# A change to a kernel

A Trainium2 kernel in Tile for eight cores. Each change is traced through the code before it is run; then its result is given, and at the end why.

## The inputs

From the reference program:

~~~python
D_MODEL = 1024
BATCH = 1
SEQ = 256
DEPTH = 2
N_MIXERS = 2
N_RG_LAYERS = (DEPTH + 1) // 2
N_AT_LAYERS = DEPTH // 2
NORM_EPS = 1e-6
LRU_WIDTH = D_MODEL
LRU_N_BLOCKS = 4
LRU_BLOCK_W = LRU_WIDTH // LRU_N_BLOCKS
CONV_WIDTH = 4
LRU_C = 8.0
A_MIN, A_MAX = 0.9, 0.999
ATT_WIDTH = D_MODEL
N_HEADS = 8
HEAD_DIM = ATT_WIDTH // N_HEADS
ROT_DIM = HEAD_DIM // 4
ROPE_THETA = 500000.0
MOBA_BLOCK = 256
MOBA_TOPK = 3
Q_CHUNK = 16
kernel_name = "hybrid_rglru_moba_gated"
_drawn_inputs = setup_float32
def setup_float32(seed: int = 0) -> dict:
    key = jax.random.key(0)
    ks = jax.random.split(key, 20)
    na, nb = N_RG_LAYERS, N_AT_LAYERS
    f32 = jnp.float32
    def nrm(k, shape, fan_in):
        return jax.random.normal(k, shape, f32) * (fan_in ** -0.5)
    a_c = jax.random.uniform(ks[9], (na, LRU_WIDTH), f32, A_MIN, A_MAX)
    a0 = a_c ** (1.0 / LRU_C)
    lam = jnp.log(a0) - jnp.log1p(-a0)
    return {
        "x": jax.random.normal(ks[0], (BATCH, SEQ, D_MODEL), f32),
        "rg_norm": 1.0 + 0.02 * jax.random.normal(ks[1], (na, D_MODEL), f32),
        "rg_w_in": nrm(ks[2], (na, D_MODEL, 2 * LRU_WIDTH), D_MODEL),
        "rg_conv_w": nrm(ks[3], (na, CONV_WIDTH, LRU_WIDTH), CONV_WIDTH),
        "rg_conv_b": 0.01 * jax.random.normal(ks[4], (na, LRU_WIDTH), f32),
        "rg_w_rgate": nrm(ks[5], (na, LRU_N_BLOCKS, LRU_BLOCK_W, LRU_BLOCK_W), LRU_BLOCK_W),
        "rg_b_rgate": 0.01 * jax.random.normal(ks[6], (na, LRU_N_BLOCKS, LRU_BLOCK_W), f32),
        "rg_w_igate": nrm(ks[7], (na, LRU_N_BLOCKS, LRU_BLOCK_W, LRU_BLOCK_W), LRU_BLOCK_W),
        "rg_b_igate": 0.01 * jax.random.normal(ks[8], (na, LRU_N_BLOCKS, LRU_BLOCK_W), f32),
        "rg_lambda": lam,
        "rg_w_out": nrm(ks[10], (na, LRU_WIDTH, D_MODEL), LRU_WIDTH),
        "at_norm": 1.0 + 0.02 * jax.random.normal(ks[11], (nb, D_MODEL), f32),
        "at_w_in": nrm(ks[12], (nb, D_MODEL, 4 * ATT_WIDTH), D_MODEL),
        "at_w_out": nrm(ks[13], (nb, ATT_WIDTH, D_MODEL), ATT_WIDTH),
        "final_norm": 1.0 + 0.02 * jax.random.normal(ks[14], (D_MODEL,), f32),
    }
def setup_float32(seed=0):
    import zlib
    import numpy as np
    out = dict(_drawn_inputs(seed))
    spreads = {}
    factors = {'rg_norm': 6.063,
     'rg_b_rgate': 8.0,
     'rg_b_igate': 8.0,
     'at_norm': 8.0,
     'final_norm': 2.879}
    for name, (base, spread) in spreads.items():
        noise = np.random.default_rng([zlib.crc32(name.encode()), seed]).standard_normal(out[name].shape)
        drawn = base * np.exp(spread * noise) if base else spread * noise
        out[name] = __import__('jax').numpy.asarray(drawn.astype(out[name].dtype))
    for name, factor in factors.items():
        out[name] = (out[name] * factor).astype(out[name].dtype)
    return out
def setup_inputs():
    return {k: jnp.asarray(v).astype(jnp.bfloat16) for k, v in setup_float32(0).items()}
~~~

## The kernel

This version passes the check below.

~~~python
import contextlib
import math
import numpy as np
import concourse.bass as bass
from concourse import mybir
AF = mybir.ActivationFunctionType
OP = mybir.AluOpType
AX = mybir.AxisListType
BF = mybir.dt.bfloat16
F32 = mybir.dt.float32
HF = mybir.dt.float16
ALL8 = ("core_a", "core_b", "hbm")
PAIR = ("core_a", "core_b")
def input_shard_spec():
    return {
        "rg_conv_w": (None, None, PAIR),
        "rg_conv_b": (None, PAIR),
        "rg_w_rgate": (None, PAIR, None, "hbm"),
        "rg_b_rgate": (None, PAIR, "hbm"),
        "rg_w_igate": (None, PAIR, None, "hbm"),
        "rg_b_igate": (None, PAIR, "hbm"),
        "rg_lambda": (None, ALL8),
        "rg_w_out": (None, None, ALL8),
        "at_norm": (None, ALL8),
        "at_w_out": (None, None, ALL8),
        "final_norm": (ALL8,),
    }
def rope_tables():
    pos = np.arange(256, dtype=np.float32)
    inv = np.float32(500000.0) ** (-np.arange(0, 32, 2, dtype=np.float32) / np.float32(32))
    ang = (pos[:, None] * inv[None, :]).astype(np.float32)
    c, s = np.cos(ang).T, np.sin(ang).T
    t = np.zeros((32, 512), np.float16)
    t[0:16, 0:256] = c
    t[16:32, 0:256] = c
    t[0:16, 256:512] = s
    t[16:32, 256:512] = s
    return t
def kernel(tc, ins, outs):
    nc = tc.nc
    out = outs[0]
    x = ins["x"]
    EPS = 1e-6
    ET = mybir.EngineType
    V, S, G, T = nc.vector, nc.scalar, nc.gpsimd, nc.tensor
    rope_d = nc.inline_tensor(rope_tables(), name="rope_tab")
    NLE = "natural_log_exp_and_others"
    EXPS = "exp_and_others"
    with (
        tc.sbuf_pool(name="sb", bufs=1) as sb,
        tc.psum_pool(name="ps", bufs=1) as pp,
        tc.manual_schedule(engines={ET.PE, ET.Activation, ET.DVE, ET.SP, ET.Pool}),
    ):
        def st(shape, dt, name):
            return sb.tile(shape, dt, name=name)
        def pt(shape, dt, name, bank):
            return pp.tile(shape, dt, name=name, tag=f"bank{bank}")
        zw = st([128, 512], BF, "zw")
        V.memset(zw[:], 0.0)
        win = ins["rg_w_in"][0].rearrange("(p k) c -> p k c", k=8)
        wa_src = ins["at_w_in"][0].rearrange("(k p) c -> p k c", p=128)
        xr = [st([128, 1024], BF, f"xr{t}") for t in range(2)]
        nc.sync.dma_start(out=xr[0][:], in_=x[0, 0:128])
        S.dma_start(out=xr[1][:], in_=x[0, 128:256])
        S.preload_act_table_set(NLE)
        lamc, brow, gatc = st([128, 1], BF, "lamc"), st([1, 256], BF, "brow"), st([128, 1], BF, "gatc")
        S.dma_start(out=lamc[:], in_=ins["rg_lambda"][0].unsqueeze(1))
        S.dma_start(out=brow[:, 0:128], in_=ins["rg_b_rgate"][0])
        S.dma_start(out=brow[:, 128:256], in_=ins["rg_b_igate"][0])
        onesb = st([128, 128], BF, "onesb")
        G.memset(onesb[:], 1.0)
        ident = st([128, 128], BF, "ident")
        G.affine_select(ident[:], onesb[:], pattern=[[-1, 128]], compare_op=OP.is_equal, fill=0.0, base=0, channel_multiplier=1)
        prmA = st([5, 256], BF, "prmA")
        gx = st([128, 8], BF, "gx")
        G.dma_start(out=gx[:], in_=ins["rg_norm"][0].rearrange("(p k) -> p k", k=8))
        G.dma_start(out=prmA[0:4, :], in_=ins["rg_conv_w"][0])
        G.dma_start(out=prmA[4:5, :], in_=ins["rg_conv_b"][:, :])
        def pair(shape, dt, name):
            return [st(shape, dt, f"{name}{t}") for t in range(2)]
        y = [st([128, 64], HF, f"y{i}") for i in range(4)]
        ye = pair([128, 8, 128], HF, "ye")
        x1g = [st([128, 64], HF, f"x1g{i}") for i in range(4)]
        x1e = pair([128, 8, 128], HF, "x1e")
        s1, s1e = st([128, 2], F32, "s1"), st([128, 8, 2], F32, "s1e")
        og, oe = pair([128, 128], HF, "og"), pair([128, 8, 128], HF, "oe")
        fin, fine = [pair([128, 64], BF, f"fin{t}") for t in range(2)], pair([128, 8, 128], BF, "fine")
        s3, s3e = pair([128, 2], F32, "s3"), pair([128, 8, 2], F32, "s3e")
        gfin = st([128, 128], BF, "gfin")
        shared = [b[:] for b in (*ye, *x1e, s1e, *oe, *fine, *s3e)]
        coll = contextlib.ExitStack()
        cc = coll.enter_context(tc.collective(replica_groups=[list(range(8))], shared_outs=shared, sems=15))
        onesf = st([128, 128], F32, "onesf")
        G.memset(onesf[:], 1.0)
        identf = st([128, 128], F32, "identf")
        G.affine_select(identf[:], onesf[:], pattern=[[-1, 128]], compare_op=OP.is_equal, fill=0.0, base=0, channel_multiplier=1)
        epst = st([128, 1], F32, "epst")
        G.memset(epst[:], EPS)
        xb = st([128, 2, 259], HF, "xb")
        G.memset(xb[:, :, 0:3], 0.0)
        pid = nc.sync.partition_id()
        wxb = [st([128, 4, 256], BF, f"wxb{h}") for h in range(2)]
        for h in range(2):
            nc.sync.dma_start(out=wxb[h][:], in_=win[:, 4 * h:4 * h + 4, bass.ds((pid // 2) * 256, 256)])
        wg = st([128, 8, 128], BF, "wg")
        nc.sync.dma_start(out=wg[:], in_=win[:, :, bass.ds(pid * 128 + 1024, 128)])
        wri = st([128, 2, 256], BF, "wri")
        nc.sync.dma_start(out=wri[:, :, 0:128], in_=ins["rg_w_rgate"][0, 0].rearrange("(j p) e -> p j e", p=128))
        nc.sync.dma_start(out=wri[:, :, 128:256], in_=ins["rg_w_igate"][0, 0].rearrange("(j p) e -> p j e", p=128))
        wo1 = st([128, 8, 128], BF, "wo1")
        nc.sync.dma_start(out=wo1[:], in_=ins["rg_w_out"][0].rearrange("(k p) d -> p k d", p=128))
        xc = st([128, 2, 128], BF, "xc")
        nc.sync.dma_start(out=xc[:], in_=x[0].rearrange("(t p) d -> p t d", p=128)[:, :, bass.ds(pid * 128, 128)])
        nc.sync.dma_start(out=gatc[:], in_=ins["at_norm"][0].unsqueeze(1))
        wa = [st([128, 8, 128], BF, f"wa{j}") for j in range(4)]
        wo2 = st([128, 8, 128], BF, "wo2")
        for j in (1, 0):
            nc.sync.dma_start(out=wa[j][:], in_=wa_src[:, :, bass.ds(pid * 128 + 1024 * j, 128)])
        ropet = st([32, 512], HF, "rope")
        nc.sync.dma_start(out=ropet[:], in_=rope_d[:, :])
        nc.sync.dma_start(out=wa[3][:], in_=wa_src[:, :, bass.ds(pid * 128 + 1024 * 3, 128)])
        def warm(n, w=None, bank=7):
            dps = pt([128, 512], F32, "warm", bank)
            for _ in range(n):
                T.matmul(dps[:], zw[:, 0:128] if w is None else w, zw[:], start=True, stop=True)
        warm(5)
        xT = st([128, 8, 256], HF, "xT")
        ssq = st([128, 2], F32, "ssq")
        scr = [st([128, 1024], BF, f"scr{t}") for t in range(2)]
        xps = [pt([128, 2, 256], BF, f"xTp{b}", (4, 0, 1, 7)[b]) for b in range(4)]
        def xslot(k):
            return xps[k // 2][:, k % 2, :]
        for k in range(8):
            T.transpose(xslot(k)[:, 0:128], xr[0][:, k::8], ident[:])
        gxf = st([128, 8], F32, "gxf")
        V.scalar_tensor_tensor(scr[0][:], xr[0][:], 1.0, xr[0][:], OP.mult, OP.mult, accum_out=ssq[:, 0:1])
        V.tensor_copy(gxf[:], gx[:])
        for k in range(8):
            T.transpose(xslot(k)[:, 128:256], xr[1][:, k::8], ident[:])
        S.activation(scr[1][:], xr[1][:], AF.Square, accum_out=ssq[:, 1:2])
        lnms = st([128, 2], F32, "lnms")
        rst1 = st([128, 2], F32, "rst1")
        S.activation(lnms[:], ssq[:], AF.Ln, bias=epst[:], scale=1.0 / 1024)
        pps = pt([128, 16], BF, "prmp", 6)
        T.transpose(pps[:, 0:5], prmA[:, 0:128], ident[0:5, 0:5])
        T.transpose(pps[:, 6:11], prmA[:, 128:256], ident[0:5, 0:5])
        prm = st([128, 2, 6], F32, "prm")
        r1hl = st([128, 2, 2], BF, "r1hl")
        def xcopy(k):
            if k < 6:
                V.tensor_scalar(xT[:, k, :], xslot(k), gxf[:, k:k + 1], None, OP.mult)
            else:
                S.activation(xT[:, k, :], xslot(k), AF.Copy, scale=gxf[:, k:k + 1])
        for k in range(3):
            xcopy(k)
        V.tensor_copy(prm[:, 0, 0:5], pps[:, 0:5])
        V.tensor_copy(prm[:, 1, 0:5], pps[:, 6:11])
        S.activation(rst1[:], lnms[:], AF.Exp, scale=-0.5)
        S.activation(r1hl[:, 0, :], lnms[:], AF.Exp, scale=-0.5)
        xcopy(6)
        xcopy(7)
        xcopy(3)
        V.tensor_tensor(r1hl[:, 1, :], rst1[:], r1hl[:, 0, :], OP.subtract)
        xcopy(4)
        xcopy(5)
        lamf, gatf_ = st([128, 1], F32, "lamf"), st([128, 1], F32, "gatf")
        V.tensor_copy(lamf[:], lamc[:])
        lam = lamf[:]
        l4 = st([128, 4], F32, "l4")
        V.tensor_scalar(l4[:, 0:1], lam, -1.0, None, OP.mult)
        V.tensor_tensor(l4[:, 0:1], l4[:, 0:1], lam, OP.min)
        dgc = st([128, 2, 4, 128], HF, "dgc")
        for j in range(2):
            for tap in range(4):
                G.affine_select(dgc[:, j, tap, :], prm[:, j, tap:tap + 1].broadcast_to([128, 128]), pattern=[[-1, 128]], compare_op=OP.is_equal, fill=0.0, base=0, channel_multiplier=1)
        rbp = pt([128, 256], F32, "rB1p", 5)
        rB1 = st([128, 256], F32, "rB1")
        xbp = [pt([128, 256], F32, f"xbp{j}", 2 + j) for j in range(2)]
        def in_mm(k, start=False, stop=False, js=(0, 1)):
            for j in js:
                T.matmul(xbp[j][:], wxb[k // 4][:, k % 4, j * 128:(j + 1) * 128], xT[:, k, :], start=start, stop=stop)
        for k in (0, 1, 2, 3):
            in_mm(k, start=(k == 0))
        for t in range(2):
            for h in range(2):
                T.matmul(rbp[:, t * 128:(t + 1) * 128], r1hl[:, h, t:t + 1].broadcast_to([128, 128]), ident[:], start=(h == 0), stop=(h == 1))
        S.activation(rB1[:], rbp[:], AF.Copy)
        for j in range(2):
            for k in (6, 4, 7, 5):
                in_mm(k, stop=(k == 5), js=(j,))
        gps = pt([128, 256], F32, "gps", 6)
        def g_mm(k):
            T.matmul(gps[:], wg[:, k, :], xT[:, k, :], start=(k == 0), stop=(k == 7))
        gp = [pt([128, 256], F32, f"gate{gi}", (4, 7)[gi]) for gi in range(2)]
        for gi in range(2):
            T.matmul(gp[gi][:], brow[0:1, gi * 128:(gi + 1) * 128], onesb[0:1, :].unsqueeze(1).broadcast_to([1, 2, 128]), start=True, stop=False)
        S.activation(l4[:, 1:2], l4[:, 0:1], AF.Exp)
        S.activation(l4[:, 2:3], l4[:, 1:2], AF.Ln, bias=1.0)
        S.preload_act_table_set(EXPS)
        for j in range(2):
            V.tensor_tensor(xb[:, j, 3:259], xbp[j][:], rB1[:], OP.mult)
        cl = st([128, 2], F32, "cl")
        V.scalar_tensor_tensor(l4[:, 3:4], lam, 0.0, l4[:, 2:3], OP.min, OP.subtract)
        V.tensor_scalar(cl[:, 0:1], l4[:, 3:4], 4.0, None, OP.mult)
        cvp = [pt([128, 256], F32, f"cvp{j}", j) for j in range(2)]
        xcv = st([128, 2, 256], HF, "xcv")
        for j in range(2):
            for tap in range(4):
                T.matmul(cvp[j][:], dgc[:, j, tap, :], xb[:, j, tap:tap + 256], start=(tap == 0), stop=(tap == 3))
        V.tensor_scalar(xcv[:, 0, :], cvp[0][:], prm[:, 0, 4:5], None, OP.add)
        V.tensor_scalar(xcv[:, 1, :], cvp[1][:], prm[:, 1, 4:5], None, OP.add)
        hv = V.partition_id() % 2
        mask = st([128, 128], BF, "mask")
        zeros = st([128, 128], F32, "zeros")
        G.memset(zeros[:], 0.0)
        G.affine_select(mask[:], zeros[:], pattern=[[-1, 128]], compare_op=OP.is_ge, fill=-1e30, base=0, channel_multiplier=1)
        mask2 = st([128, 256], BF, "mask2")
        G.memset(mask2[:, 0:128], 0.0)
        G.affine_select(mask2[:, 128:256], zeros[:], pattern=[[1, 128]], compare_op=OP.is_ge, fill=-1e30, base=0, channel_multiplier=-1)
        rotm = st([128, 128], HF, "rotm")
        G.memset(rotm[:], 0.0)
        G.memset(zeros[0:32, 0:16], -1.0)
        G.affine_select(rotm[0:32, 0:16], zeros[0:32, 0:16], pattern=[[-1, 16]], compare_op=OP.is_equal, fill=0.0, base=-16, channel_multiplier=1)
        G.affine_select(rotm[0:32, 16:32], onesf[0:32, 0:16], pattern=[[-1, 16]], compare_op=OP.is_equal, fill=0.0, base=0, channel_multiplier=1)
        sA, snk1, snq1 = st([128, 2, 128], HF, "sA"), st([128, 128], HF, "snk1"), st([128, 128], HF, "snq1")
        for b in (sA, snk1, snq1):
            G.memset(b[:], 0.0)
        def gate_mm(gi, j):
            T.matmul(gp[gi][:], wri[:, j, gi * 128:(gi + 1) * 128], xcv[:, j, :], start=False, stop=(j == 1))
        for k in (0, 1, 2):
            g_mm(k)
        gate_mm(0, 0)
        gate_mm(1, 0)
        g_mm(3)
        gate_mm(0, 1)
        gate_mm(1, 1)
        for k in (4, 5, 6, 7):
            g_mm(k)
        tr = st([128, 256], F32, "tr")
        S.activation(tr[:], gp[0][:], AF.Tanh, scale=0.5)
        ti = st([128, 256], F32, "ti")
        S.activation(ti[:], gp[1][:], AF.Tanh, scale=0.5)
        a = st([128, 256], F32, "a")
        S.activation(a[:], tr[:], AF.Exp, bias=cl[:, 0:1], scale=cl[:, 0:1])
        gs = st([128, 256], F32, "gs")
        V.scalar_tensor_tensor(gs[:], gps[:], 0.25, rB1[:], OP.mult, OP.mult)
        tg = st([128, 256], F32, "tg")
        S.activation(tg[:], gs[:], AF.Tanh, scale=2.0)
        S.preload_act_table_set("sqrt_and_others")
        V.tensor_scalar(a[:], a[:], 1.0, None, OP.min)
        a2 = st([128, 256], F32, "a2")
        V.tensor_tensor(a2[:], a[:], a[:], OP.mult)
        mu = st([128, 256], F32, "mu")
        for c in (slice(0, 128), slice(128, 256)):
            S.activation(mu[:, c], a2[:, c], AF.Sqrt, bias=1.0, scale=-1.0)
        S.preload_act_table_set(NLE)
        xi = st([128, 256], F32, "xi")
        V.scalar_tensor_tensor(xi[:], ti[:], 1.0, xcv[:, bass.ds(hv, 1), :].rearrange("p o s -> p (o s)"), OP.add, OP.mult)
        sg = st([128, 256], F32, "sg")
        V.scalar_tensor_tensor(sg[:], tg[:], 1.0, gs[:], OP.add, OP.mult)
        fB = st([128, 256], F32, "fB")
        V.tensor_scalar(fB[:], rB1[:], 1.0, None, OP.min)
        fr, f2n = st([128, 2], F32, "fr"), st([128, 2], F32, "f2n")
        V.tensor_scalar(fr[:], rst1[:], 1.0, None, OP.min)
        V.scalar_tensor_tensor(f2n[:], fr[:], 1.0 / 1024, fr[:], OP.mult, OP.mult)
        V.tensor_copy(gatf_[:], gatc[:])
        gatf = gatf_[:]
        u = st([128, 256], F32, "u")
        V.tensor_tensor(u[:, 0:128], xi[:, 0:128], mu[:, 0:128], OP.mult)
        G.tensor_tensor(u[:, 128:256], xi[:, 128:256], mu[:, 128:256], OP.mult)
        nsem = [0]
        def xchg(dst, src):
            i = nsem[0]
            nsem[0] += 1
            inc = cc.remote_dma_broadcast_einops(dst, src[:], remote_sem=cc.sems[i], repeat="R p f -> S p R f")
            cc.wait_inc(cc.sems[i], inc, acquire=[dst])
        hs = st([128, 256], F32, "hscan")
        def scan(i):
            c = slice(i * 128, (i + 1) * 128)
            V.tensor_tensor_scan(hs[:, c], a[:, c], u[:, c], hs[:, 127:128] if i else 0.0, OP.mult, OP.add)
        def gate_y(i):
            c = slice(i * 64, (i + 1) * 64)
            V.tensor_tensor(y[i][:], hs[:, c], sg[:, c], OP.mult)
            xchg(ye[i // 2][:, :, (i % 2) * 64:(i % 2) * 64 + 64], y[i])
        scan(0)
        gate_y(0)
        gate_y(1)
        scan(1)
        gate_y(2)
        gate_y(3)
        x1p = [pt([128, 64], F32, f"x1p{i}", (0, 1, 3, 5)[i]) for i in range(4)]
        for i in range(4):
            T.matmul(x1p[i][:], xc[:, i // 2, :], ident[:, (i % 2) * 64:(i % 2) * 64 + 64], start=True, stop=False)
        warm(14)
        sq = pair([128, 128], BF, "sq")
        sqp = pt([128, 2], F32, "sqp", 6)
        for i in range(4):
            for r in range(8):
                T.matmul(x1p[i][:], wo1[:, r, :], ye[i // 2][:, r, (i % 2) * 64:(i % 2) * 64 + 64], start=False, stop=(r == 7))
            V.scalar_tensor_tensor(x1g[i][:], x1p[i][:], gatf, fB[:, i * 64:i * 64 + 64], OP.mult, OP.mult)
            S.activation(sq[i // 2][:, (i % 2) * 64:(i % 2) * 64 + 64], x1p[i][:], AF.Square)
            xchg(x1e[i // 2][:, :, (i % 2) * 64:(i % 2) * 64 + 64], x1g[i])
        kq0 = pt([128, 2, 128], F32, "kq0", 1)
        k1p, q1p = pt([128, 128], F32, "k1p", 3), pt([128, 128], F32, "q1p", 4)
        def proj(dst, w, i):
            for r in range(8):
                T.matmul(dst, wa[w][:, r, :], x1e[i // 2][:, r, (i % 2) * 64:(i % 2) * 64 + 64], start=(r == 0), stop=(r == 7))
        proj(kq0[:, 1, 0:64], 1, 0)
        for t in range(2):
            T.matmul(sqp[:, t:t + 1], sq[t][:], onesb[:, 0:1], start=True, stop=True)
        proj(kq0[:, 0, 0:64], 0, 0)
        V.scalar_tensor_tensor(s1[:], sqp[:], 128.0 * EPS, f2n[:], OP.add, OP.mult)
        xchg(s1e[:], s1)
        V.memset(wa[2][:, 0, 0:1], 0.0)
        nc.sync.dma_start(out=wa[2][:], in_=wa_src[:, :, bass.ds(pid * 128 + 1024 * 2, 128)])
        V.memset(wo2[:, 0, 0:1], 0.0)
        nc.sync.dma_start(out=wo2[:], in_=ins["at_w_out"][0].rearrange("(k p) d -> p k d", p=128))
        nc.sync.dma_start(out=gfin[:], in_=ins["final_norm"][:].unsqueeze(0).broadcast_to([128, 128]))
        kqs0 = st([128, 2, 128], HF, "kqs0")
        k1s, q1s = st([128, 128], HF, "k1s"), st([128, 128], HF, "q1s")
        kqn = st([128, 4, 128], HF, "kqn")
        rp0 = pt([128, 2, 128], F32, "rp0", 5)
        rpk1, rpq1 = pt([128, 128], F32, "rpk1", 2), pt([128, 128], F32, "rpq1", 3)
        g2p = [pt([128, 128], F32, f"g2p{t}", t) for t in range(2)]
        rb2p = [pt([128, 128], F32, f"rB2p{t}", (6, 7)[t]) for t in range(2)]
        ssq2, ln2, rst2f = (st([128, 2], F32, n) for n in ("ssq2", "ln2", "rst2f"))
        rB2 = pair([128, 128], F32, "rB2")
        rhl = st([128, 2, 2], BF, "rhl")
        vp = [None, None]
        gs2, e2, sg2 = (pair([128, 128], F32, n) for n in ("gs2", "e2", "sg2"))
        vs = st([128, 2, 128], HF, "vs")
        C4 = 128.0 ** -0.25
        def g2_mm(t, r0, r1):
            for r in range(r0, r1):
                T.matmul(g2p[t][:], wa[3][:, r, :], x1e[t][:, r, :], start=(r == 0), stop=(r == 7))
        def v_mm(t, r0=0, r1=8):
            if r0 == 0:
                vp[t] = pt([128, 128], F32, f"vp{t}", (6, 3)[t])
            for r in range(r0, r1):
                T.matmul(vp[t][:], x1e[t][:, r, :], wa[2][:, r, :], start=(r == 0), stop=(r == 7))
        def v_out(t):
            S.activation(vs[:, t, :], vp[t][:], AF.Copy, scale=rst2f[:, t:t + 1])
        def rope(part, kq, sn, t, n):
            c, d = slice(t * 128, (t + 1) * 128), slice(256 + t * 128, 256 + (t + 1) * 128)
            cos, sin = ropet[:, c], ropet[:, d]
            if n == 2:
                cos, sin = (a_.unsqueeze(1).broadcast_to([32, 2, 128]) for a_ in (cos, sin))
            V.tensor_tensor((sn if part else kq)[0:32], kq[0:32], sin if part else cos, OP.mult)
        def rope_mm(dst, kq, sn):
            T.matmul(dst[:], ident[:], kq[:], start=True, stop=False)
            T.matmul(dst[:], rotm[:], sn[:], start=False, stop=True)
        def gate_in(t):
            V.tensor_tensor(gs2[t][:], g2p[t][:], rB2[t][:], OP.mult)
        def gate_e(t, n):
            if n == 0:
                S.activation(e2[t][:], gs2[t][:], AF.Exp, scale=-1.0)
            elif n == 1:
                S.activation(e2[t][:], e2[t][:], AF.Ln, bias=1.0)
            else:
                S.activation(e2[t][:], e2[t][:], AF.Exp, scale=-1.0)
        def gate_out(t):
            V.tensor_tensor(sg2[t][:], gs2[t][:], e2[t][:], OP.mult)
        nm = pair([128, 1], HF, "nm")
        scp = [pt([128, 128 * (t + 1)], F32, f"sc{t}", (5, 4)[t]) for t in range(2)]
        stp = [pt([128, t + 1, 128], F32, f"st{t}", (7, 2)[t]) for t in range(2)]
        pT = [st([128, t + 1, 128], HF, f"pT{t}") for t in range(2)]
        rsp, op_ = [None, None], [None, None]
        def score_mm(t):
            n = 128 * (t + 1)
            q = kqn[:, 3 * t, :]
            T.matmul(scp[t][:], q, kqn[:, 1:2 + t, :], start=True, stop=False)
            T.matmul(scp[t][:, n - 128:n], ident[:], mask[:], start=False, stop=True)
        def scoreT_mm(t):
            n = 128 * (t + 1)
            q = kqn[:, 3 * t, :]
            T.matmul(stp[t][:], ident[:], mask2[:, 256 - n:256], start=True, stop=False)
            for b in range(t + 1):
                T.matmul(stp[t][:, b, :], kqn[:, 1 + b, :], q, start=False, stop=False)
        def row_max(t):
            V.tensor_reduce(nm[t][:], scp[t][:], AX.X, OP.max, negate=True)
        def max_mm(t):
            i_ = ident[:].unsqueeze(1).broadcast_to([128, t + 1, 128])
            T.matmul(stp[t][:], nm[t][:].broadcast_to([128, 128]), i_, start=False, stop=True)
        def prob_exp(t):
            S.activation(pT[t][:], stp[t][:], AF.Exp)
        rs_col = [None, None]
        rsi = pair([128, 1], BF, "rsi")
        def rs_mm(t):
            rs_col[t] = pt([128, 1], F32, f"rsc{t}", t)
            for b in range(t + 1):
                T.matmul(rs_col[t][:], pT[t][:, b, :], onesb[:, 0:1], start=(b == 0), stop=(b == t))
            with nc.allow_low_precision(reason="reciprocal rounded once to bf16"):
                V.reciprocal(rsi[t][:], rs_col[t][:])
        def rb_mm(t):
            rsp[t] = pt([128, 128], F32, f"rsp{t}", t)
            T.matmul(rsp[t][:], rsi[t][:].broadcast_to([128, 128]), ident[:], start=True, stop=True)
        def pv_mm(t):
            op_[t] = pt([128, 128], F32, f"op{t}", (5, 4)[t])
            for b in range(t + 1):
                T.matmul(op_[t][:], vs[:, b, :], pT[t][:, b, :], start=(b == 0), stop=(b == t))
        def gate_norm(t):
            V.tensor_tensor(sg2[t][:], sg2[t][:], rsp[t][:], OP.mult)
        def og_out(t):
            V.tensor_tensor(og[t][:], op_[t][:], sg2[t][:], OP.mult)
            xchg(oe[t][:], og[t])
        proj(kq0[:, 1, 64:128], 1, 1)
        proj(kq0[:, 0, 64:128], 0, 1)
        S.activation(kqs0[:], kq0[:], AF.Copy)
        for i in (2, 3):
            proj(k1p[:, (i % 2) * 64:(i % 2) * 64 + 64], 1, i)
            proj(q1p[:, (i % 2) * 64:(i % 2) * 64 + 64], 0, i)
        V.tensor_reduce(ssq2[:], s1e[:].rearrange("p r t -> p t r"), AX.X, OP.add)
        S.activation(ln2[:], ssq2[:], AF.Ln)
        S.activation(rst2f[:], ln2[:], AF.Exp, scale=-0.5)
        S.activation(rhl[:, 0, :], ln2[:], AF.Exp, scale=-0.5)
        S.activation(k1s[:], k1p[:], AF.Copy)
        S.activation(q1s[:], q1p[:], AF.Copy)
        rope(1, kqs0, sA, 0, 2)
        rope(0, kqs0, sA, 0, 2)
        V.tensor_tensor(rhl[:, 1, :], rst2f[:], rhl[:, 0, :], OP.subtract)
        rope(1, k1s, snk1, 1, 1)
        rope(1, q1s, snq1, 1, 1)
        rope(0, k1s, snk1, 1, 1)
        rope(0, q1s, snq1, 1, 1)
        def rb2_mm(h):
            for t in range(2):
                T.matmul(rb2p[t][:], rhl[:, h, t:t + 1].broadcast_to([128, 128]), ident[:], start=(h == 0), stop=(h == 1))
        g2_mm(0, 0, 2)
        rb2_mm(0)
        rb2_mm(1)
        for t in range(2):
            S.activation(rB2[t][:], rb2p[t][:], AF.Copy)
        rope_mm(rp0, kqs0, sA)
        g2_mm(0, 2, 5)
        rope_mm(rpk1, k1s, snk1)
        rope_mm(rpq1, q1s, snq1)
        g2_mm(0, 5, 8)
        g2_mm(1, 0, 2)
        V.scalar_tensor_tensor(kqn[:, 0:2, :], rp0[:], C4, rB2[0][:].unsqueeze(1).broadcast_to([128, 2, 128]), OP.mult, OP.mult)
        V.scalar_tensor_tensor(kqn[:, 2, :], rpk1[:], C4, rB2[1][:], OP.mult, OP.mult)
        V.scalar_tensor_tensor(kqn[:, 3, :], rpq1[:], C4, rB2[1][:], OP.mult, OP.mult)
        score_mm(0)
        scoreT_mm(0)
        gate_in(0)
        row_max(0)
        gate_e(0, 0)
        g2_mm(1, 2, 4)
        score_mm(1)
        row_max(1)
        gate_e(0, 1)
        g2_mm(1, 4, 8)
        gate_in(1)
        max_mm(0)
        prob_exp(0)
        gate_e(0, 2)
        gate_out(0)
        gate_e(1, 0)
        scoreT_mm(1)
        v_mm(0, 0, 2)
        max_mm(1)
        prob_exp(1)
        v_mm(0, 2, 5)
        rs_mm(0)
        v_mm(0, 5, 8)
        V.tensor_scalar(vs[:, 0, :], vp[0][:], rst2f[:, 0:1], None, OP.mult)
        v_mm(1, 0, 3)
        rb_mm(0)
        gate_norm(0)
        v_mm(1, 3, 4)
        rs_mm(1)
        gate_e(1, 1)
        v_mm(1, 4, 7)
        pv_mm(0)
        v_mm(1, 7, 8)
        gate_e(1, 2)
        gate_out(1)
        og_out(0)
        v_out(1)
        rb_mm(1)
        gate_norm(1)
        pv_mm(1)
        og_out(1)
        ssq3, l3, r3 = (pair([128, 1], F32, n) for n in ("ssq3", "l3", "r3"))
        def sum3(t):
            if t == 0:
                V.tensor_reduce(ssq3[t][:], s3e[t][:].rearrange("p r o -> p (r o)"), AX.X, OP.add)
                return
            S.activation(scr[1][:, 0:16], s3e[t][:].rearrange("p r o -> p (r o)"), AF.Copy, accum_out=ssq3[t][:])
        x2p = [[pt([128, 64], F32, f"x2p{t}{h}", ((6, 2), (7, 3))[t][h]) for h in range(2)] for t in range(2)]
        for t in range(2):
            for h in range(2):
                c = slice(h * 64, h * 64 + 64)
                T.matmul(x2p[t][h][:], ident[:], xc[:, t, c], start=True, stop=False)
                for r in range(8):
                    T.matmul(x2p[t][h][:], ye[t][:, r, :], wo1[:, r, c], start=False, stop=False)
        for t in range(2):
            for h in range(2):
                c = slice(h * 64, h * 64 + 64)
                for r in range(8):
                    T.matmul(x2p[t][h][:], oe[t][:, r, :], wo2[:, r, c], start=False, stop=(r == 7))
                S.activation(scr[0][:, c], x2p[t][h][:], AF.Square, accum_out=s3[t][:, h:h + 1])
            xchg(s3e[t][:], s3[t])
            i, inc = nsem[0], 0
            nsem[0] += 1
            for h in range(2):
                c = slice(h * 64, h * 64 + 64)
                V.tensor_tensor(fin[t][h][:], x2p[t][h][:], gfin[:, c], OP.mult)
                if t == 1 and h == 0:
                    sum3(0)
                inc += cc.remote_dma_broadcast_einops(fine[t][:, :, c], fin[t][h][:], remote_sem=cc.sems[i], repeat="R p f -> S p R f")
            cc.wait_inc(cc.sems[i], inc, acquire=[fine[t][:]])
        coll.close()
        o = pair([128, 8, 128], BF, "o")
        def out_part(t, r, n, eng):
            V.tensor_scalar(o[t][:, r:r + n, :], fine[t][:, r:r + n, :], r3[t][:], None, OP.mult)
            eng.dma_start(out=out[0, t * 128:(t + 1) * 128, r * 128:(r + n) * 128], in_=o[t][:, r:r + n, :].rearrange("p r d -> p (r d)"))
        def rstd3(t):
            S.activation(l3[t][:], ssq3[t][:], AF.Ln, bias=epst[:], scale=1.0 / 1024)
            S.activation(r3[t][:], l3[t][:], AF.Exp, scale=-0.5)
        rstd3(0)
        sum3(1)
        rstd3(1)
        out_part(0, 0, 4, nc.sync)
        out_part(0, 4, 4, nc.sync)
        out_part(1, 0, 4, nc.sync)
        out_part(1, 4, 4, nc.sync)
~~~

## The check

Each version is built for the chip and then run in the instruction-level simulator with its race detector on. The run must end, and the outputs must be finite and agree with the reference within bounds. A version can fail by a data race, a semaphore race, a deadlock, NaN or inf, wrong values, a read of memory that it has not written, or a refusal by the build. The simulator fills memory that was never written with NaN and refuses most reads of bytes that still belong to an earlier tile. Tile gives a tile its slot at its first write; tiles of one tag take their slots in the order in which the code first writes them, while other ready work may be reordered; a deadlock over slots is found when the kernel is built.

## Change 1, to the kernel above

~~~diff
--- before.py
+++ after.py
@@ -210,13 +210,11 @@
         V.tensor_scalar(xcv[:, 0, :], cvp[0][:], prm[:, 0, 4:5], None, OP.add)
         V.tensor_scalar(xcv[:, 1, :], cvp[1][:], prm[:, 1, 4:5], None, OP.add)
         hv = V.partition_id() % 2
-        mask = st([128, 128], BF, "mask")
         zeros = st([128, 128], F32, "zeros")
         G.memset(zeros[:], 0.0)
-        G.affine_select(mask[:], zeros[:], pattern=[[-1, 128]], compare_op=OP.is_ge, fill=-1e30, base=0, channel_multiplier=1)
         mask2 = st([128, 256], BF, "mask2")
         G.memset(mask2[:, 0:128], 0.0)
-        G.affine_select(mask2[:, 128:256], zeros[:], pattern=[[1, 128]], compare_op=OP.is_ge, fill=-1e30, base=0, channel_multiplier=-1)
+        G.affine_select(mask2[:, 128:256], zeros[:], pattern=[[-1, 128]], compare_op=OP.is_ge, fill=-1e30, base=0, channel_multiplier=1)
         rotm = st([128, 128], HF, "rotm")
         G.memset(rotm[:], 0.0)
         G.memset(zeros[0:32, 0:16], -1.0)
@@ -361,28 +359,26 @@
         def gate_out(t):
             V.tensor_tensor(sg2[t][:], gs2[t][:], e2[t][:], OP.mult)
         nm = pair([128, 1], HF, "nm")
+        msc = [st([128, 128 * (t + 1)], F32, f"msc{t}") for t in range(2)]
         scp = [pt([128, 128 * (t + 1)], F32, f"sc{t}", (5, 4)[t]) for t in range(2)]
         stp = [pt([128, t + 1, 128], F32, f"st{t}", (7, 2)[t]) for t in range(2)]
         pT = [st([128, t + 1, 128], HF, f"pT{t}") for t in range(2)]
         rsp, op_ = [None, None], [None, None]
         def score_mm(t):
-            n = 128 * (t + 1)
             q = kqn[:, 3 * t, :]
-            T.matmul(scp[t][:], q, kqn[:, 1:2 + t, :], start=True, stop=False)
-            T.matmul(scp[t][:, n - 128:n], ident[:], mask[:], start=False, stop=True)
+            T.matmul(scp[t][:], q, kqn[:, 1:2 + t, :], start=True, stop=True)
         def scoreT_mm(t):
-            n = 128 * (t + 1)
             q = kqn[:, 3 * t, :]
-            T.matmul(stp[t][:], ident[:], mask2[:, 256 - n:256], start=True, stop=False)
             for b in range(t + 1):
-                T.matmul(stp[t][:, b, :], kqn[:, 1 + b, :], q, start=False, stop=False)
+                T.matmul(stp[t][:, b, :], kqn[:, 1 + b, :], q, start=(b == 0), stop=False)
         def row_max(t):
-            V.tensor_reduce(nm[t][:], scp[t][:], AX.X, OP.max, negate=True)
+            V.tensor_tensor_reduce(msc[t][:], scp[t][:], mask2[:, 128 - 128 * t:256], -1.0, 3e38, OP.add, OP.min, nm[t][:])
         def max_mm(t):
             i_ = ident[:].unsqueeze(1).broadcast_to([128, t + 1, 128])
             T.matmul(stp[t][:], nm[t][:].broadcast_to([128, 128]), i_, start=False, stop=True)
         def prob_exp(t):
             S.activation(pT[t][:], stp[t][:], AF.Exp)
+            G.affine_select(pT[t][:, t, :], pT[t][:, t, :], pattern=[[1, 128]], compare_op=OP.is_ge, fill=0.0, base=0, channel_multiplier=-1)
         rs_col = [None, None]
         rsi = pair([128, 1], BF, "rsi")
         def rs_mm(t):
@@ -473,8 +469,8 @@
         pv_mm(0)
         v_mm(1, 7, 8)
         gate_e(1, 2)
+        og_out(0)
         gate_out(1)
-        og_out(0)
         v_out(1)
         rb_mm(1)
         gate_norm(1)
~~~

### Trace

1. The diff, in order.
 - Mask hunk: drops the `mask` tile and its `affine_select`. The right half of `mask2` changes to pattern `[[-1,128]]`, multiplier 1.
 - Score hunk: adds `msc` tiles of 128 and 256 F32 columns (1.5 KiB per partition in all). `score_mm` becomes one matmul (banks 5 and 4).
 - `scoreT_mm` loses its mask matmul and uses `start=(b == 0)` (banks 7 and 2).
 - `row_max` becomes `tensor_tensor_reduce` into `msc[t]` and `nm[t]`.
 - `prob_exp` gains an in-place Pool `affine_select` on `pT[t][:, t, :]`.
 - Schedule hunk: `og_out(0)` moves ahead of `gate_out(1)`.

2. The new `mask2`. Columns 0:128 are 0. In columns 128:256, row p column j keeps 0 where p - j >= 0 and holds -1e30 elsewhere. `score_mm` uses `q` as the stationary operand, so `scp` is [query, key], and the kept half is key <= query. `row_max(0)` takes `mask2[:, 128:256]` (128 columns against `scp[0]`'s 128). `row_max(1)` takes `mask2[:, 0:256]` (256 against 256). The shapes and the triangle agree. `zeros` is overwritten with -1.0 only by the later `G.memset(zeros[0:32, 0:16], -1.0)`, which Tile orders after the select that reads it.

3. Is any reader of the old `mask` or the old triangle left? `mask` was read only in `score_mm`, and that line is gone. `mask2` was read in `scoreT_mm`, and that line is gone too. Both names are accounted for.

4. The operands of the new `row_max`: `scp` in PSUM, `mask2` in SBUF, output `msc` in SBUF F32, accumulator `nm` in SBUF HF. There is one PSUM tensor input, which the Trainium skill's PSUM page allows on VectorE (at most one). Reading the arguments as scale -1.0, initial 3e38, add, then min, the result is min over keys of -(s + mask), which is -max over allowed keys. 3e38 lies below the fp32 maximum, and masked entries become about 1e30 in F32, still finite. Each row has its diagonal key, so `nm` is a real score of a few hundred at most and fits fp16. The Trainium skill does not say how this instruction's argument list is checked; nothing printed contradicts the reading.

5. Does dropping the mask matmul leave `stp[1]` accumulating on stale data? Trips for t=1: b=0 writes columns 0:128 with `start=True`, and b=1 writes 128:256 with `start=False`. Both halves lie in one 2 KiB bank (2 x 128 x 4 = 1024 bytes). The Trainium skill's PSUM page states that the first matmul's flag clears the written bits of the whole bank over the quadrants it writes, and that a later unflagged matmul overwrites where the bit is clear. So b=1 overwrites. Then `max_mm(1)` adds over all 256 columns, whose bits are now all set. For t=0 there is only b=0, with `start=True`. PE matmuls run in program order, so the clear precedes b=1.

6. The exponent's input. Before the change, `stp` held mask + s, and `max_mm` added -max, so masked entries entered `AF.Exp` near -1e30 and gave 0. Now the future entries hold s_future - max_allowed, with no mask. How large is that?

7. Sizes from the inputs. `at_norm` is about 1 multiplied by the factor 8.0. The normalised residual has mean square 1, so its gained mean square is about 64. `at_w_in` is drawn with variance 1/1024 over 1024 inputs, so each q and k element has variance about 64. `kqn` applies `C4 = 128.0 ** -0.25` to both q and k, so a score is q.k / sqrt(128), with a standard deviation near 64 * sqrt(128) / sqrt(128) = 64.

8. First row by hand, t=0, query 0: the only allowed key is 0, so max = s(0,0). The 127 future keys give s(0,j) - s(0,0), each with a spread near 90. The largest of 127 draws of standard deviation 64 is roughly 2.5 deviations, or 160, above the mean; minus one draw for s(0,0), this is typically 100 to 250. A middle row, query 64: the max of 65 allowed keys is near 150, and the best of 63 future keys is comparable, so differences of tens are common. Last row, query 127: no future key, nothing exceeds 0. For t=1 the diagonal block has the same pattern, softened by 128 always-allowed keys.

9. What does `S.activation(pT[t][:], stp[t][:], AF.Exp)` write for these? `pT` is HF (fp16), whose maximum is 65504, about exp(11.1). Even the fp32 exponent overflows past about 88.7. Early rows of both 128-query tiles, and many in the middle, exceed 11, so +inf is written to `pT`. Nothing between `max_mm` and the activation clamps the value.

10. Does the following Pool select remove it? It uses pattern `[[1,128]]`, multiplier -1, so it keeps query >= key in the [key, query] layout and fills 0.0 elsewhere. The orientation is right, and a select replaces rather than multiplies, so inf need not become NaN in `rs_mm` or `pv_mm`. Block 0 of `pT[1]` is fully allowed and has no positive exponent beyond rounding. The final sums could therefore be right, yet inf has already been an instruction's result in SBUF before the select runs.

11. Ordering of the select. ScalarE writes `pT`, Pool rewrites it, and PE reads it in `rs_mm` and `pv_mm`. Tile derives the semaphores from these accesses. The Pool operands are in SBUF only, so the ban on PSUM for Pool is respected. Each core reads only its own 16 partitions of what ScalarE wrote, so no Pool-to-Pool dependency arises.

12. The moved `og_out(0)`. It reads `op_[0]` (after `pv_mm(0)`) and `sg2[0]` (after `gate_norm(0)`), both earlier in the code. `gate_out(1)` touches `gs2[1]`, `e2[1]` and `sg2[1]`, which are disjoint. `nsem` order is unchanged, since `og_out(0)` still precedes `og_out(1)`. Bank 5's `op0` follows `sc0`, whose last reader is `row_max(0)`, earlier. No cycle forms.

13. Weighing. Masks, shapes, bank bits, slots and queue order close. What remains is step 9: with scores of spread near 64, unmasked future logits overflow the exponent on any schedule, and inf lands in `pT` on the way. The remaining doubt is that the select discards those values, so a check of only the final outputs would let it through. The forecast is that inf turns up on the way, at the first `prob_exp(0)`.

Verdict before the run: it produces NaN or inf (chance of passing: 27 in 100).

### Result

The version produced NaN or inf.

~~~text
concourse.bass_interp.WorkerFailure: Worker process crashed during simulation: 1 (exit code 1), 2 (exit code 1), 3 (exit code 1), 4 (exit code 1), 5 (exit code 1), 6 (exit code 1), 7 (exit code 1), 8 (exit code 1)
Worker 1 raised bass_rust.NonfiniteError: dt.float32@st0_523_set:[[128, 128], [1, 128]]_acted has 42 nonfinite elements, 0.25634765625%
(The other workers' errors are in this exception's `raised`, and on stderr.)
~~~

## Trying a fix

Step 9 found it: in `prob_exp(0)`, 42 of the 128 x 128 elements from `st0` leave `AF.Exp` nonfinite in float32, 0.256%. The logits need an upper bound before the exponent; a clamp there keeps the mask matmuls out and covers `st1` too.

~~~diff
--- before.py
+++ after.py
@@ -378,4 +378,5 @@
             T.matmul(stp[t][:], nm[t][:].broadcast_to([128, 128]), i_, start=False, stop=True)
         def prob_exp(t):
+            V.tensor_scalar(stp[t][:], stp[t][:], 8.0, None, OP.min)
             S.activation(pT[t][:], stp[t][:], AF.Exp)
             G.affine_select(pT[t][:, t, :], pT[t][:, t, :], pattern=[[1, 128]], compare_op=OP.is_ge, fill=0.0, base=0, channel_multiplier=-1)
~~~

Clamped at 8.0, the exponent gives at most about 2981, finite in fp32 and fp16, and the select still zeroes future keys. Allowed logits exceed 0 only by the fp16 rounding of `nm`, well under 8, so they stay unchanged. The VectorE write to PSUM is fp32, follows `max_mm` and precedes the read, with no cycle in the queues. Doubt remains over the in-place Pool select and the reduce's values, which the crash left unchecked. Chance of passing: 85 in 100.

The patched version passed the check.

The pass confirms that bounding the logits cures the fault: the exponential itself no longer overflows, and the select still zeroes future keys. It also bears out the in-place select and the reduce's values within the check's bounds; the patched version was not run on a chip. The patch gives up a direct step from `max_mm` to the activation, since ScalarE now waits for a VectorE clamp. An additive mask in `scoreT_mm` is another place, at the price of a matmul that the change removed.

## Why change 1 failed

The deciding rule comes from the message: a nonfinite activation result is refused even if a later instruction would discard it. Before the change, the `mask2` matmul in `scoreT_mm` protected the same exponential.

On a chip, by the printed code, the select replaces every overflowed entry before `rs_mm` and `pv_mm` read it, so only the checker objects (not run).

The trace in hindsight. The forecast was right. Steps 6 to 9 decided it, and they hold.

Step 9 leaned mainly on the fp16 limit of `pT`. The message names a float32 value, so the limit that was met is the 88.7 which the step gives second; what the cast to `pT` would have held was not run.

The result settles the doubt of step 13: the check looks at intermediate results, not only at outputs. Step 4's reading of the `tensor_tensor_reduce` arguments was a guess; the patched version keeps that line and passes. The runs showed no second fault.

To carry over. When a softmax mask moves from before the exponential to after it, while the row maximum still covers only allowed entries, bound the unmasked logits minus that maximum against the exponential's float32 range and the range of the dtype it is written to. A later select does not satisfy a checker that inspects the activation's result.
